# A change to a kernel

A Trainium2 kernel in Tile for eight cores. Each change is traced through the code before it is run; then its result is given, and at the end why.

## The inputs

From the reference program:

~~~python
D_MODEL = 1024
BATCH = 1
SEQ = 1024
DEPTH = 1
CHUNK = 64
EPS = 1e-6
SB_HEADS = 8
SB_HEAD_DIM = 64
SB_WIDTH = SB_HEADS * SB_HEAD_DIM
SB_BLOCK = 128
DN_HEADS = 4
DN_HEAD_DIM = 128
DN_WIDTH = DN_HEADS * DN_HEAD_DIM
CONV_WIDTH = 4
DN_CHUNK = CHUNK
ADA_SCALE = 0.3
IN_SIZES = [SB_WIDTH] * 4 + [DN_WIDTH] * 4 + [DN_HEADS] * 2 + [D_MODEL] * 2
IN_COLS = sum(IN_SIZES)
IN_SPLITS = [int(s) for s in np.cumsum(IN_SIZES)[:-1]]
kernel_name = "hybrid_stickbreak_gated_deltanet_block"
_drawn_inputs = setup_float32
def setup_float32(seed: int = 0) -> dict:
    key = jax.random.key(0)
    ks = jax.random.split(key, 16)
    f32 = jnp.float32
    D = D_MODEL
    nrm = lambda k, shape, s: jax.random.normal(k, shape, f32) * s
    dt = jnp.exp(jax.random.uniform(ks[10], (DEPTH, DN_HEADS), f32, math.log(1e-3), math.log(1e-1)))
    return {
        "x": nrm(ks[0], (BATCH, SEQ, D), 1.0),
        "c": nrm(ks[1], (BATCH, D), 1.0),
        "ada_w": nrm(ks[2], (DEPTH, D, 3 * D), ADA_SCALE * D ** -0.5),
        "ada_b": nrm(ks[3], (DEPTH, 3 * D), 0.02),
        "norm_g": 1.0 + nrm(ks[4], (DEPTH, D), 0.02),
        "w_in": nrm(ks[5], (DEPTH, D, IN_COLS), D ** -0.5),
        "sb_q_g": 1.0 + nrm(ks[6], (DEPTH, SB_HEAD_DIM), 0.02),
        "sb_k_g": 1.0 + nrm(ks[7], (DEPTH, SB_HEAD_DIM), 0.02),
        "conv_w": nrm(ks[8], (DEPTH, CONV_WIDTH, 3 * DN_WIDTH), CONV_WIDTH ** -0.5),
        "dn_a_log": jnp.log(jax.random.uniform(ks[9], (DEPTH, DN_HEADS), f32, 1.0, 16.0)),
        "dn_dt_bias": dt + jnp.log(-jnp.expm1(-dt)),
        "dn_norm_g": 1.0 + nrm(ks[11], (DEPTH, DN_HEAD_DIM), 0.02),
        "w_branch_sb": nrm(ks[12], (DEPTH, SB_WIDTH, D), SB_WIDTH ** -0.5),
        "w_branch_dn": nrm(ks[13], (DEPTH, DN_WIDTH, D), DN_WIDTH ** -0.5),
        "w_out": nrm(ks[14], (DEPTH, D, D), D ** -0.5),
    }
def setup_float32(seed=0):
    import zlib
    import numpy as np
    out = dict(_drawn_inputs(seed))
    spreads = {}
    factors = {'ada_b': 6.337,
     'norm_g': 8.0,
     'sb_q_g': 8.0,
     'sb_k_g': 8.0,
     'dn_a_log': 6.049,
     'dn_dt_bias': 2.745,
     'dn_norm_g': 8.0}
    for name, (base, spread) in spreads.items():
        noise = np.random.default_rng([zlib.crc32(name.encode()), seed]).standard_normal(out[name].shape)
        drawn = base * np.exp(spread * noise) if base else spread * noise
        out[name] = __import__('jax').numpy.asarray(drawn.astype(out[name].dtype))
    for name, factor in factors.items():
        out[name] = (out[name] * factor).astype(out[name].dtype)
    return out
def setup_inputs():
    return {k: jnp.asarray(v).astype(jnp.bfloat16) for k, v in setup_float32(0).items()}
~~~

## The kernel

This version passes the check below. Parts that the changes do not touch are left out, as marked.

~~~python
import random
import numpy as np
import ml_dtypes
import concourse.bass as bass
from concourse import mybir
from concourse.libnrt import PhysicalAddress, get_dma_mask_from_physical, logical_to_physical_core_id
F32 = mybir.dt.float32
BF = mybir.dt.bfloat16
AF = mybir.ActivationFunctionType
OP = mybir.AluOpType
AX = mybir.AxisListType
GROUPS = [list(range(8))]
P = 128
def input_shard_spec():
    ax = ("core_a", "core_b", "hbm")
# ... lines 16 to 86 stand in the diff
    masks = []
    for l in range(7):
        b = 1 << l
        same = (i[:, None] // (2 * b)) == (i[None, :] // (2 * b))
        low = ((i[:, None] // b) % 2 == 1) & ((i[None, :] // b) % 2 == 0)
        masks.append((same & low).astype(np.float32))
# ... lines 93 to 104 left out
def kernel(tc, ins, outs):
# ... lines 106 to 113 left out
    cbf_d = nc.inline_tensor(cbf, name="cbf")
    cf_d = nc.inline_tensor(cf, name="cf32")
# ... lines 116 to 129 stand in the diff
        SP = mybir.EngineType.SP
        PE = mybir.EngineType.PE
        DVE = mybir.EngineType.DVE
# ... lines 133 to 151 left out
        xt = [T([P, 1024], BF, f"xt{i}") for i in range(4)]
# ... lines 153 to 189 left out
        onesb = cb[:, P:2 * P]
# ... lines 191 to 211 left out
        hm = T([P, 8, 516], BF, "hm")
# ... lines 213 to 224 left out
        def prange(m, pst, xs, dst, base, dve=1):
            tp = pst([P, 2, 512], BF, name="tp")
            for kk_ in range(2):
                k = 2 * m + kk_
                for q in range(4):
                    nc.tensor.transpose(tp[:, kk_, q * P:(q + 1) * P], xs[q][:, k * P:(k + 1) * P], ident)
            for kk_ in range(2):
                k = 2 * m + kk_
                if kk_ == 0 or m == 3:
                    nc.vector.tensor_scalar(out=dst[:, k, base:base + 512], in0=tp[:, kk_, :], scalar1=mod[:, 1, k:k + 1],
                                            scalar2=mod[:, 0, k:k + 1], op0=OP.mult, op1=OP.add)
                else:
                    nc.scalar.activation(dst[:, k, base:base + 512], tp[:, kk_, :], AF.Identity, scale=mod[:, 1, k:k + 1], bias=mod[:, 0, k:k + 1])
        xhh = T([3, 1024], BF, "xhh")
        gqk = T([64, 1], F32, "gqk")
        gb = T([P, 1024], F32, "gb")
# ... lines 241 to 252 left out
        eg = T([P, 512], F32, "eg")
# ... lines 254 to 265 left out
        be = T([P, 4], F32, "be")
# ... lines 267 to 269 left out
        rqs = T([P, 8], F32, "rqs")
        vzf = T([P, 8, P], BF, "vzf")
# ... lines 272 to 278 stand in the diff
        ng = sm1T[:, 0:8]
        ce = T([P, 8], F32, "ce")
        nc.scalar.activation(ce[:], sm1T[:, 8:16], AF.Exp, scale=-1.0)
        nc.vector.tensor_scalar_add(ce[:], ce[:], 1.0)
        nc.vector.reciprocal(ce[:], ce[:])
# ... lines 284 to 290 stand in the diff
        mloc = T([P, 3], F32, "mloc")
        nc.vector.tensor_tensor(out=mloc[:], in0=mp[:], in1=sm1T[:, 16:19], op=OP.add)
        mall = T([P, 8, 3], F32, "mall")
        gather(mall[:], mloc[:], **AGP)
# ... lines 295 to 304 stand in the diff
        sqstat(0, 2)
        sqstat(0, 3)
        rstd(0, 4)
        for i in (0, 1, 3):
            nc.vector.tensor_scalar_mul(xt[i][:], xt[i][:], rs[:, i:i + 1])
        nc.scalar.activation(xt[2][:], xt[2][:], AF.Identity, scale=rs[:, 2:3])
        junkh = wk.tile([3, 1024], BF, name="junkh", tag="w", bufs=2)
# ... lines 312 to 315 left out
        nc.vector.tensor_copy(smT[:], smq[:, 0:15])
        dg = T([P, 12, P], BF, "dg")
        for s in (1, 0, 2):
            for j in range(4):
# ... lines 320 to 332 stand in the diff
            nc.vector.tensor_copy(zf[:, 2 * g:2 * g + 2, :], fr["zb", g][:])
        def f_ba():
            ba = zf[:, :, 128:136]
            nc.vector.tensor_copy(beta[:], ba[:, :, bass.ds(head, 1)].rearrange("p c o -> p (c o)"))
            nc.vector.tensor_copy(av[:], ba[:, :, bass.ds(head + 4, 1)].rearrange("p c o -> p (c o)"))
# ... lines 338 to 353 left out
        def f_beta():
# ... lines 355 to 361 stand in the diff
        def f_hh():
            nc.vector.tensor_tensor(out=hh[:], in0=fr["tph"][:, :, 0:3], in1=mod[:, 3, :].unsqueeze(2).broadcast_to([P, 8, 3]), op=OP.mult)
# ... lines 364 to 370 stand in the diff
            if s == 2:
                nc.scalar.copy(pT[s][:, 4:516], pps[s][:])
# ... lines 373 to 385 stand in the diff
        def act_t(s):
            sg = wk.tile([P, 512], F32, name="sgc", tag="t512", bufs=3)
            nc.scalar.activation(sg[:], pps[s][:], AF.Tanh, scale=0.5)
            sgs_[s] = sg
        def act_m(s):
            nc.vector.scalar_tensor_tensor(out=cT[s][:], in0=sgs_[s][:], scalar=1.0, in1=pps[s][:], op0=OP.add, op1=OP.mult)
        trlf = trl[:].rearrange("p c i -> p (c i)")
        def f_trl():
# ... lines 394 to 411 stand in the diff
            nc.vector.tensor_scalar_add(rk[:], fr["kqn"][:], 4e-6)
# ... lines 413 to 419 stand in the diff
            fr["sgz"] = wk.tile([P, 4, P], F32, name="sgz", tag="t512", bufs=3)
            nc.scalar.activation(fr["sgz"][:], zf[:, :, 0:128], AF.Tanh, scale=0.5)
        M = T([P, 4, P], BF, "M")
        def f_m(c):
            nc.vector.scalar_tensor_tensor(out=M[:, c, :], in0=fr["kk"][:, c, :], scalar=bb[:, c:c + 1], in1=E[:, c, :], op0=OP.mult, op1=OP.mult)
        sbs = {}
        hv = hall[:].rearrange("p (h q) k i -> p q k h i", q=2)
        def proj_pieces(q):
# ... lines 428 to 434 stand in the diff
            def sq():
# ... lines 436 to 444 stand in the diff
                nc.scalar.copy(qS[:, q * 512:q * 512 + 512], v["qk"][64:128, :])
            def lns():
                v["rks"] = wk.tile([64, 512], F32, name="rks", tag="t512", bufs=3)
                v["rqt"] = wk.tile([P, 4], F32, name="rqt")
                nc.scalar.activation(v["rks"][:], v["kns"][:], AF.Ln, bias=eps[0:64])
                nc.scalar.activation(v["rqt"][:], v["qns"][:], AF.Ln, bias=eps[:])
# ... lines 451 to 453 left out
            def kfin():
                nc.vector.tensor_scalar_mul(rqs[:, q * 4:q * 4 + 4], v["rqt"][:], -0.125)
# ... lines 456 to 462 stand in the diff
                nc.scalar.copy(vzf[:, q * 4:q * 4 + 4, :], v["vz"][:])
            return dict(qk=qk, sq=sq, kn=kn, qcopy=qcopy, lns=lns, exps=exps, kfin=kfin, vz=vz, vcopy=vcopy)
        osb = T([P, 8, 64], BF, "osb")
        sgm = T([P, 16, P], BF, "sgm")
        st = {}
        kpb = [T([P, 1025], F32, f"kp{i}") for i in range(3)]
        for i in range(3):
# ... lines 470 to 476 stand in the diff
            st[j, "wtp"] = wtp
        def p_wc(j, a):
            e = min(a + 4, j + 1)
# ... lines 480 to 486 stand in the diff
        def p_os(j):
            nc.vector.tensor_mul(osb[:, (j % 4) * 2 + j // 4, :], st[j, "ov"][:], zS[:, j, :])
        dgt = T([P, 8, P], BF, "dgt")
# ... lines 490 to 502 stand in the diff
        wbs = T([P, 4, 1024], BF, "wbs")
        wb2, wo = [None], [None, None]
# ... lines 505 to 507 left out
        def load_wo(g):
# ... lines 509 to 516 stand in the diff
            gather(hall[:].rearrange("p r k i -> p r (k i)"), hw[:].rearrange("p k i -> p (k i)"), **AGP)
            gated_loads()
        add("hw", "DVE", 0.45, lambda: nc.vector.tensor_copy(hw[:], hm[:, :, bass.ds(head * 128 + 4, 128)]), bias=99)
# ... lines 520 to 522 left out
        add("tph", "PE", 0.25, f_tph, deps=["xhh"], alloc=("W", "tph"))
        add("hh", "DVE", 0.25, f_hh, deps=["tph", "modh"], uses=["tph"])
# ... lines 525 to 562 left out
        G2 = [P, 2, P]
        idb = ident.unsqueeze(1).broadcast_to(G2)
        Tm, Um, Ys, tl = [None, None], [None, None], [None, None], {}
# ... lines 566 to 571 left out
            add(f"B0{g}", "DVE", 0.2, lambda g=g: b_0(g), deps=[f"M{2 * g}", f"M{2 * g + 1}"])
# ... lines 573 to 579 stand in the diff
            Um[g] = wk.tile(G2, BF, name="Um", tag=f"Um{g}")
            nc.vector.tensor_tensor(out=Um[g][:], in0=idb, in1=tl["b0", g][:], op=OP.subtract)
        def t_0(g):
            Tm[g] = wk.tile(G2, BF, name="Tm", tag=f"Tm{g}")
            nc.vector.tensor_tensor(out=Tm[g][:], in0=idb, in1=B[0][:, 2 * g:2 * g + 2, :], op=OP.subtract)
        def y_c(l, g):
            Ys[g] = wk.tile(G2, BF, name="Y", tag=f"Y{g}")
# ... lines 587 to 595 left out
        for g in range(2):
# ... lines 597 to 599 left out
            for l in range(1, 7):
# ... lines 601 to 606 left out
                if l < 6:
                    add(f"tm{l}{g}", "PE", 2 * U1, lambda l=l, g=g: mm2(("t", l, g), lambda c: Ys[g][:, c, :], lambda c: Tm[g][:, c, :]),
                        deps=[f"Y{l}{g}", f"T{l - 1}{g}", f"um{l}{g}"], alloc=("A", f"t{l}{g}"))
                    add(f"T{l}{g}", "DVE", 0.34, lambda l=l, g=g: t_a(l, g), deps=[f"tm{l}{g}"], uses=[f"t{l}{g}"])
                    last.append(f"tm{l}{g}")
                add(f"U{l}{g}", "DVE", 0.34, lambda l=l, g=g: u_a(l, g), deps=[f"um{l}{g}"], uses=[f"u{l}{g}"])
        kv = T([P, 4, 2, P], BF, "kv", tag="xt3")
# ... lines 614 to 620 stand in the diff
            return lambda c: t_[:, c * P:(c + 1) * P]
# ... lines 622 to 624 left out
        add("be", "DVE", 0.08, lambda: nc.vector.scalar_tensor_tensor(out=be[:], in0=ec[:, 0, :], scalar=-1.0, in1=bb[:], op0=OP.mult, op1=OP.mult), deps=["ec", "bb"])
        add("zs2", "DVE", 0.6, lambda: nc.vector.scalar_tensor_tensor(out=zs[:], in0=fr["sgz"][:], scalar=1.0, in1=zf[:, :, 0:128], op0=OP.add, op1=OP.mult), deps=["sgz"], uses=["sgz"])
# ... lines 627 to 631 left out
        add("ktm", "PE", 4 * U1, lambda: tr4("ktp", c4(kT)), deps=["m1"], alloc=("A", "ktp"))
        add("kv0", "DVE", 0.6, lambda: nc.vector.tensor_tensor(out=kv[:, :, 0, :], in0=tl["ktp"][:], in1=bc(be[:]), op=OP.mult), deps=["ktm", "be"], uses=["ktp"])
        add("Kt", "DVE", 0.6, lambda: nc.vector.tensor_tensor(out=Kt[:], in0=tl["ktp"][:], in1=bc(ec[:, 1, :]), op=OP.mult), deps=["ktm", "ec"], uses=["ktp"])
        add("vtm", "PE", 4 * U1, lambda: tr4("vtp", c4(vT)), deps=["m2"], alloc=("A", "vtp"))
        add("kv1", "DVE", 0.6, lambda: nc.vector.tensor_tensor(out=kv[:, :, 1, :], in0=tl["vtp"][:], in1=bc(br[:]), op=OP.mult), deps=["vtm", "br"], uses=["vtp"])
        add("etm", "PE", 4 * U1, lambda: tr4("etp", lambda c: Em[:, c, :]), deps=["Em"], alloc=("A", "etp"))
        def f_ets():
            tl["ETs"] = T([P, 512], BF, "ETs", tag="B0")
# ... lines 640 to 659 stand in the diff
        add("rq0", "DVE", 0.08, lambda: nc.vector.tensor_scalar_add(rq[:], tl["qn"][:], 4e-6), deps=["qnm"], uses=["qn"])
        add("rq1", "POOL", 1.0, lambda: nc.gpsimd.tensor_tensor(out=rq[:], in0=rq[:], in1=mhalf[:, 0:4], op=OP.pow), deps=["rq0"])
# ... lines 662 to 668 left out
        WU = T([P, 4, 2, P], BF, "WU", tag="xt2")
# ... lines 670 to 680 stand in the diff
                nc.tensor.matmul(tl["ba", g][:, 0, c, :], WU[:, h_, 0, :], Kt[:, h_, :], start=True, stop=False)
                nc.tensor.matmul(tl["ba", g][:, 0, c, :], ident, dgl[:, h_, :], start=False, stop=True)
        S = [None] * 5
        def f_s1():
            S[1] = T([P, P], BF, "S1")
            nc.scalar.copy(S[1][:], tl["ba", 0][:, 1, 0, :])
        dgl = T([P, 4, P], BF, "dgl")
        add("dgl", "POOL", 1.1, lambda: nc.gpsimd.tensor_tensor(out=dgl[:], in0=ident.unsqueeze(1).broadcast_to([P, 4, P]), in1=bc(ec[:, 2, :]), op=OP.mult), deps=["ec"])
        def f_at(g):
            if g == 0:
                nc.vector.tensor_copy(AT[:, 0:2, :], tl["ba", 0][:, 0])
# ... lines 692 to 697 left out
        for g in range(2):
            add(f"wpm{g}", "PE", 4 * U1, lambda g=g: f_wp(g), deps=[f"U6{g}", "kv0", "kv1"], alloc=("A", f"wp{g}"))
            if g == 0:
                add("WU0", "ACT", 0.5, lambda: nc.scalar.copy(WU[:, 0:2], tl["wp", 0][:]), deps=["wpm0"], uses=["wp0"])
            else:
                add("WU1", "DVE", 0.6, lambda: nc.vector.tensor_copy(WU[:, 2:4], tl["wp", 1][:]), deps=["wpm1"], uses=["wp1"])
            add(f"bam{g}", "PE", 6 * U1, lambda g=g: f_ba(g), deps=[f"WU{g}", "Kt", "dgl"], alloc=("A", f"ba{g}"))
        add("S1", "ACT", 0.25, f_s1, deps=["bam0"], uses=["ba0"])
        for g in range(2):
            add(f"AT{g}", "ACT" if g else "DVE", 0.33, lambda g=g: f_at(g), deps=[f"bam{g}"], uses=[f"ba{g}"])
        add("Bc0", "ACT", 0.4, lambda: f_bc(0), deps=["bam0", "egm", "gps", "S1"], uses=["ba0"])
# ... lines 709 to 715 stand in the diff
            nc.vector.tensor_tensor(out=S[c + 1][:], in0=tl["s", c][:], in1=tl["Bc"][:, c, :], op=OP.add)
        for c in range(1, 4):
            add(f"sm{c}", "PE", U1, lambda c=c: f_sp(("s", c), AT[:, c, :], S[c][:]), deps=[f"AT{c // 2}", f"S{c}"], alloc=("A", f"s{c}"))
# ... lines 719 to 725 stand in the diff
        add("Qh", "DVE", 0.62, lambda: nc.vector.tensor_tensor(out=Qh[:].rearrange("p c i -> p (c i)"), in0=qe[:], in1=tl["qp"][:].rearrange("p c i -> p (c i)"), op=OP.add),
            deps=["qpm", "qe"], uses=["qp"])
# ... lines 728 to 733 left out
        def f_dn(c):
# ... lines 735 to 741 stand in the diff
            osq = wk.tile([P, P], F32, name="osq")
# ... lines 743 to 745 left out
        for c in range(4):
            if c < 3:
                add(f"dm{c}", "PE", U1, lambda c=c: f_sp(("d", c), AT[:, c, :], D[c][:]), deps=[f"D{c}", f"AT{c // 2}"], alloc=("A", f"d{c}"))
# ... lines 749 to 755 left out
        add("fo1", "POOL", 1.0, lambda: nc.gpsimd.tensor_tensor(out=fo[:], in0=fo[:], in1=mhalf[:, 0:4], op=OP.pow), deps=["fo0"])
# ... lines 757 to 762 left out
        ydT = T([P, 8, P], BF, "ydT", tag="xt1")
# ... lines 764 to 774 stand in the diff
        add("dtm", "PE", 8 * U1, f_dt, deps=["rdn"], alloc=("A", "dtp"))
        add("dT", "DVE", 0.45, lambda: nc.vector.tensor_scalar_mul(dT[:], tl["dtp"][:], smT[:, 14:15]), deps=["dtm"], uses=["dtp"])
        for ct in range(8):
            g, c = ct // 4, ct % 4
            add(f"yd{ct}", "PE", 4 * U1, lambda ct=ct: d_y(ct), deps=["dT"] + ([f"yd{ct - 1}"] if ct else []), uses=[f"ydp{g}"] if c else [], alloc=None if c else ("A", f"ydp{g}"))
            if c == 3:
                add(f"ydT{g}", "DVE", 0.62, lambda g=g: nc.vector.tensor_tensor(out=ydT[:, 4 * g:4 * g + 4, :], in0=tl["yd", g][:], in1=sgm[:, 8 + 4 * g:12 + 4 * g, :], op=OP.mult),
                    deps=[f"yd{ct}", f"sgm{2 + g}"], uses=[f"ydp{g}"])
        for q in range(2):
            p_ = proj_pieces(q)
            for k in range(4):
# ... lines 786 to 792 stand in the diff
            add(f"lns{q}", "ACT", 0.7, p_["lns"], deps=[f"kn{q}", "Tln"], uses=[f"kns{q}", f"qns{q}"], alloc=("t512", f"rks{q}"))
            add(f"exps{q}", "ACT", 0.65, p_["exps"], deps=[f"lns{q}"], uses=[f"rks{q}"])
            add(f"kf{q}", "DVE", 0.75, p_["kfin"], deps=[f"exps{q}", "gqk"], uses=[f"qk{q}", f"rks{q}"])
            add(f"vc{q}", "ACT", 0.5, p_["vcopy"], deps=[f"vz{q}3"], uses=[f"vz{q}"])
# ... lines 797 to 804 left out
        def f_sgs():
            tl["sgs"] = wk.tile([P, 8, 64], F32, name="sgs", tag="t512", bufs=3)
            nc.scalar.activation(tl["sgs"][:], vzf[:, :, 64:128], AF.Sigmoid)
        add("sgs", "ACT", 0.5, f_sgs, deps=["Tsig", "vc0", "vc1"], alloc=("t512", "sgs"))
        add("zS", "POOL", 1.1, lambda: nc.gpsimd.tensor_tensor(out=zS[:], in0=vzf[:, :, 64:128], in1=tl["sgs"][:], op=OP.mult), deps=["sgs"], uses=["sgs"])
        kpn = [0]
        def b_z(j, a):
            n = P * (j + 1)
            m = min(512, n - a)
# ... lines 814 to 820 stand in the diff
            n = P * (j + 1)
            m = min(512, n - a)
            nc.scalar.activation(st[j][:, 1024 - n + a:1024 - n + a + m], st[j, a][:, 0:m], AF.Sigmoid, scale=rqs[:, j:j + 1])
        def b_scan(j, hi, lo):
            kp = st[j]
            o = 1024 - P * (j + 1)
            nc.vector.tensor_tensor_scan(out=kp[:, o + lo:o + hi][:, ::-1], data0=kp[:, o + lo:o + hi][:, ::-1], data1=sbmask[:, o + lo:o + hi][:, ::-1],
                                         initial=kp[:, o + hi:o + hi + 1], op0=OP.mult, op1=OP.max)
        def b_w(j):
            n = P * (j + 1)
            kp, o = st[j], 1024 - n
            st[j, "w"] = wk.tile([P, 1024], BF, name="w", tag="w")
            nc.gpsimd.tensor_tensor(out=st[j, "w"][:, 0:n], in0=kp[:, o + 1:1025], in1=kp[:, o:1024], op=OP.subtract)
        for j in range(7, -1, -1):
# ... lines 835 to 843 left out
            for hi in range(n, 0, -256):
                lo = max(0, hi - 256)
# ... lines 846 to 849 left out
            add(f"wt{j}", "PE", (j + 1) * U1 * 1.3, lambda j=j: p_wt(j), deps=[f"w{j}"], uses=[f"wk{j}"], alloc=("W", f"wtp{j}"), alloc2=("wT", f"wTk{j}"))
            ws = []
            for a in range(0, j + 1, 4):
                ws.append(f"wc{j}{a}")
                add(ws[-1], "ACT", 0.1 + min(4, j + 1 - a) * 0.09, lambda j=j, a=a: p_wc(j, a), deps=[f"wt{j}"], uses=[f"wtp{j}", f"wTk{j}"])
            add(f"ov{j}", "PE", (j + 1) * U1, lambda j=j: p_ov(j), deps=ws + ["vc0", "vc1"], uses=[f"wTk{j}"], alloc=("A", f"ov{j}"))
            add(f"os{j}", "DVE", 0.16, lambda j=j: p_os(j), deps=[f"ov{j}", "zS"], uses=[f"ov{j}"])
# ... lines 857 to 875 stand in the diff
        add("sT", "ACT", 0.45, lambda: nc.scalar.copy(sT[:], tl["stp"][:]), deps=["stm"], uses=["stp"])
        for ct in range(8):
            g, c = ct // 4, ct % 4
            add(f"ys{ct}", "PE", 4 * U1, lambda ct=ct: s_y(ct), deps=["sT"] + ([f"ys{ct - 1}"] if ct else []), uses=[f"ysp{g}"] if c else [], alloc=None if c else ("A", f"ysp{g}"))
            if c == 3:
                add(f"ysT{g}", "DVE", 0.62, lambda g=g: nc.vector.tensor_tensor(out=ysT[:, 4 * g:4 * g + 4, :], in0=tl["ys", g][:], in1=sgm[:, 4 * g:4 * g + 4, :], op=OP.mult),
                    deps=[f"ys{ct}", f"sgm{g}"], uses=[f"ysp{g}"])
                add(f"yT{g}", "DVE", 0.35, lambda g=g: nc.vector.tensor_tensor(out=ysT[:, 4 * g:4 * g + 4, :], in0=ysT[:, 4 * g:4 * g + 4, :], in1=ydT[:, 4 * g:4 * g + 4, :], op=OP.add),
                    deps=[f"ysT{g}", f"ydT{g}"])
# ... lines 885 to 891 stand in the diff
            tl["tmp", n] = wk.tile([P, 256], F32, name="tmp", tag="t512", bufs=3)
            nc.vector.tensor_tensor(out=tl["tmp", n][:], in0=tl["fp", n][:], in1=gb[:, 256 * n:256 * n + 256], op=OP.mult)
        for n in range(4):
            for k in (0, 4):
                add(f"fp{n}{k}", "PE", 8 * U1, lambda n=n, k=k: f_fp(n, k), deps=["wo1", f"yT{k // 4}"] + ([f"fp{n}0"] if k else []), uses=[f"fpp{n}"] if k else [],
                    alloc=None if k else ("A", f"fpp{n}"))
            add(f"tmp{n}", "DVE", 0.37, lambda n=n: f_tmp(n), deps=[f"fp{n}4", f"gb{n // 2}"], uses=[f"fpp{n}"], alloc=("t512", f"tmpk{n}"))
# ... lines 899 to 906 stand in the diff
        def physical(logical, node):
# ... lines 908 to 923 left out
~~~

## The check

Each version is built for the chip and then run in the instruction-level simulator with its race detector on. The run must end, and the outputs must be finite and agree with the reference within bounds. A version can fail by a data race, a semaphore race, a deadlock, NaN or inf, wrong values, a read of memory that it has not written, or a refusal by the build. The simulator fills memory that was never written with NaN and refuses most reads of bytes that still belong to an earlier tile. Tile gives a tile its slot at its first write; tiles of one tag take their slots in the order in which the code first writes them, while other ready work may be reordered; a deadlock over slots is found when the kernel is built.

## Change 1, to the kernel above

~~~diff
--- before.py
+++ after.py
@@ -16,71 +16,104 @@
     return {"ada_w": (None, None, ax), "ada_b": (None, ax)}
 class _Plan:
     LAT = 0.25
-    def __init__(self, bufs, start, seed=200842, noise=4.0, hold=8.0):
+    def __init__(self, bufs, start, seeds=(), hold=4.0):
         self.bufs, self.start, self.t, self.used = bufs, start, {}, {}
-        self.rng, self.noise, self.hold = random.Random(seed), noise, hold
-    def add(self, name, eng, dur, fn, deps=(), uses=(), alloc=None, alloc2=None, ready=0.0, bias=0.0):
+        self.seeds, self.hold = seeds, hold
+    def add(self, name, eng, dur, fn, deps=(), uses=(), alloc=None, alloc2=None, ready=0.0, bias=0.0, spare=0):
         assert name not in self.t, name
         alloc = [a for a in (alloc, alloc2) if a]
         uses = tuple(uses) + tuple(a[1] for a in alloc)
-        self.t[name] = dict(n=name, e=eng, d=dur, f=fn, deps=tuple(deps), al=alloc, r=ready, b=bias)
+        ps = [k for tag, k in alloc if tag in "AZWC"]
+        sl = [(tag, k) for tag, k in alloc if tag not in "AZWC"]
+        self.t[name] = dict(n=name, e=eng, d=dur, f=fn, deps=tuple(deps), ps=ps, sl=sl, u=uses, r=ready, b=bias, sp=spare)
         for u in uses:
             self.used.setdefault(u, []).append(name)
-    def run(self, held):
-        T_, succ, indeg = self.t, {n: [] for n in self.t}, {}
+    def prepare(self):
+        T_ = self.t
+        self.succ = {n: [] for n in T_}
         for n, t in T_.items():
             for d in t["deps"]:
-                succ[d].append(n)
+                self.succ[d].append(n)
         prio = {}
         def pr(n):
             if n not in prio:
-                prio[n] = T_[n]["d"] + max([pr(m) + (self.LAT if T_[m]["e"] != T_[n]["e"] else 0) for m in succ[n]], default=0.0)
+                prio[n] = T_[n]["d"] + max([pr(m) + (self.LAT if T_[m]["e"] != T_[n]["e"] else 0) for m in self.succ[n]], default=0.0)
             return prio[n]
-        for n in T_:
+        psum = {k for t in T_.values() for k in t["ps"]}
+        for n, t in T_.items():
             pr(n)
-        psum = {k for t in T_.values() for tag, k in t["al"] if tag in "AZWC"}
-        for n in T_:
-            if any(n in self.used[k] for k in psum) and T_[n]["e"] != "PE":
-                prio[n] += self.hold
-            prio[n] += self.noise * self.rng.random()
-        order = {k: list(v) for k, v in held.items()}
-        free, end, out = {}, {}, []
-        left = dict(T_)
-        def est(t):
-            at = max(t["r"], free.get(t["e"], self.start.get(t["e"], 0.0)))
-            for d in t["deps"]:
-                if d not in end:
-                    return None
-                at = max(at, end[d] + (self.LAT if T_[d]["e"] != t["e"] else 0))
-            for tag, _ in t["al"]:
-                L = order.setdefault(tag, [])
-                nb = self.bufs[tag]
-                if len(L) >= nb:
-                    us = self.used.get(L[-nb], ())
-                    if any(u not in end for u in us):
-                        return None
-                    at = max([at] + [end[u] + self.LAT for u in us])
-            return at
-        while left:
-            best = {}
-            for n, t in left.items():
-                a = est(t)
-                if a is not None:
-                    best.setdefault(t["e"], []).append((a, n))
-            assert best, sorted(left)
-            e_, c = min(best.items(), key=lambda kv: min(kv[1])[0])
-            lo = min(c)[0]
-            a, n = max(((a, n) for a, n in c if a <= lo + 0.12), key=lambda an: prio[an[1]] + T_[an[1]]["b"])
-            t = left.pop(n)
-            for tag, key in t["al"]:
-                order[tag].append(key)
-            end[n] = a + t["d"]
-            free[t["e"]] = end[n]
+        for n, t in T_.items():
+            prio[n] += t["b"] + (self.hold if t["e"] != "PE" and any(u in psum for u in t["u"]) else 0.0)
+        self.base = prio
+    def order(self):
+        T_, LAT, bufs = self.t, self.LAT, self.bufs
+        prio = dict(self.base)
+        names = list(T_)
+        for sd in self.seeds:
+            rng = random.Random(sd)
+            for _ in range(rng.choice((1, 2, 4, 12, 40, 300))):
+                prio[rng.choice(names)] += rng.gauss(0.0, 4.0)
+        todo = {n: len(t["deps"]) for n, t in T_.items()}
+        dep_t = {n: t["r"] for n, t in T_.items()}
+        users = {u: len(v) for u, v in self.used.items()}
+        u_end = {u: 0.0 for u in self.used}
+        bank = [0.0] * 8
+        where, order, out, end = {}, {}, [], {}
+        free = dict(self.start)
+        ready = [n for n in T_ if not todo[n]]
+        while ready:
+            bt = sorted((f, b) for b, f in enumerate(bank) if f is not None)
+            best, cand = None, []
+            for n in ready:
+                t = T_[n]
+                at = max(dep_t[n], free.get(t["e"], 0.0))
+                k = len(t["ps"])
+                if k:
+                    k += t["sp"]
+                    if len(bt) < k:
+                        continue
+                    at = max(at, bt[k - 1][0])
+                ok = True
+                for tag, _ in t["sl"]:
+                    L = order.get(tag, ())
+                    if len(L) >= bufs[tag]:
+                        u = L[-bufs[tag]]
+                        if users[u]:
+                            ok = False
+                            break
+                        at = max(at, u_end[u] + LAT)
+                if ok:
+                    cand.append((at, n))
+                    if best is None or at < best[0]:
+                        best = (at, t["e"])
+            if best is None:
+                return None
+            a, n = max(((a, n) for a, n in cand if a <= best[0] + 0.12 and T_[n]["e"] == best[1]), key=lambda an: prio[an[1]])
+            t = T_[n]
+            t["banks"] = []
+            for key in t["ps"]:
+                f = max(f for f in bt if f[0] <= a)
+                bt.remove(f)
+                bank[f[1]] = None
+                where[key] = f[1]
+                t["banks"].append(f[1])
+            for tag, key in t["sl"]:
+                order.setdefault(tag, []).append(key)
+            e = end[n] = free[t["e"]] = a + t["d"]
+            for u in t["u"]:
+                users[u] -= 1
+                u_end[u] = max(u_end[u], e)
+                if not users[u] and u in where:
+                    bank[where[u]] = u_end[u] + LAT
+            ready.remove(n)
+            for m in self.succ[n]:
+                todo[m] -= 1
+                dep_t[m] = max(dep_t[m], e + (LAT if T_[m]["e"] != t["e"] else 0.0))
+                if not todo[m]:
+                    ready.append(m)
             out.append((a, n))
         self.end = end
-        for a, n in out:
-            T_[n]["f"]()
-        return out
+        return out if len(out) == len(T_) else None
 def _consts():
     i = np.arange(P)
     ident = (i[:, None] == i[None, :]).astype(np.float32)
@@ -116,14 +149,10 @@
     NB = cbf.shape[1]
     with tc.sbuf_pool(name="sb", bufs=1) as sb, tc.sbuf_pool(name="wk", bufs=2) as wk, \
             tc.psum_pool(name="ps", bufs=1) as psp:
-        def psA(shape, dt=F32, name="ps"):
-            return psp.tile(shape, dt, tag="bankA", bufs=4, name=name)
-        def psZ(shape, dt=F32, name="ps"):
-            return psp.tile(shape, dt, tag="bankZ", bufs=2, name=name)
-        def psW(shape, dt=F32, name="ps"):
-            return psp.tile(shape, dt, tag="bankW", bufs=1, name=name)
-        def psC(shape, dt=F32, name="ps"):
-            return psp.tile(shape, dt, tag="bankC", bufs=1, name=name)
+        banks, psn = [], [0]
+        def ps(shape, dt=F32, name="ps"):
+            psn[0] += 1
+            return psp.tile(shape, dt, tag=f"ps{psn[0]}", name=name, offset=2048 * (banks.pop(0) if banks else psn[0] % 8))
         def T(shape, dt, name, tag=None):
             return sb.tile(shape, dt, name=name, tag=tag or name)
         ACT = mybir.EngineType.Activation
@@ -272,7 +301,7 @@
         def bc(a):
             return a.unsqueeze(2).broadcast_to([P, 4, P])
         nc.scalar.preload_act_table_set("natural_log_exp_and_others")
-        smp = psA([P, 20], BF)
+        smp = ps([P, 20], BF)
         nc.tensor.transpose(smp[:, 0:19], sm1[:], ident[0:19, 0:19])
         sm1T = T([P, 19], F32, "sm1T")
         nc.vector.tensor_copy(sm1T[:], smp[:, 0:19])
@@ -284,7 +313,7 @@
         scb = T([P, 8], BF, "scb")
         nc.vector.tensor_mul(scb[:], ce[:], sm1T[:, 8:16])
         sqstat(1, 1)
-        mp = psA([P, 3])
+        mp = ps([P, 3])
         for j in range(3):
             for k in range(8):
                 nc.tensor.matmul(mp[:, j:j + 1], ada[:, k, j * P:(j + 1) * P], scb[:, k:k + 1], start=(k == 0), stop=(k == 7))
@@ -295,10 +324,10 @@
         mcol = mall[:].rearrange("p r f -> p (r f)")
         nc.vector.tensor_copy(wzb[0:1, 0, 0:1], mloc[0:1, 0:1])
         late_loads()
-        warm = psA([P, 384], name="warm")
+        warm = ps([P, 384], name="warm")
         for k in range(12):
             nc.tensor.matmul(warm[:], ident, ada[:, k % 8, :], start=True, stop=True)
-        smq = psC([P, 16], BF)
+        smq = ps([P, 16], BF)
         nc.tensor.transpose(smq[:, 0:15], sm[:], ident[0:15, 0:15])
         smT = T([P, 15], F32, "smT")
         sqstat(0, 0)
@@ -320,13 +349,13 @@
                 n = 3 * j + s
                 nc.gpsimd.tensor_scalar(out=dg[:, n, :], in0=ident, scalar1=smT[:, n:n + 1], scalar2=0.0, op0=OP.mult, op1=OP.add)
         for m in range(4):
-            prange(m, psA, xt[0:4], hm, 4)
+            prange(m, ps, xt[0:4], hm, 4)
         nc.gpsimd.tensor_copy(adf[:], adt[:])
         pps, sgs_, fr = {}, {}, {}
         def f_zb(c):
             g = c // 2
             if c % 2 == 0:
-                fr["zb", g] = psZ([P, 2, 136], name="zb")
+                fr["zb", g] = ps([P, 2, 136], name="zb")
             for k in range(8):
                 nc.tensor.matmul(fr["zb", g][:, c % 2, :], hm[:, k, 4 + P * c:4 + P * (c + 1)], wzb[:, k, :], start=(k == 0), stop=(k == 7))
         def f_zf(g):
@@ -355,7 +384,7 @@
             nc.vector.tensor_scalar_add(beta[:], beta[:], 1.0)
             nc.vector.reciprocal(beta[:], beta[:])
         def f_tph():
-            fr["tph"] = psW([P, 8, 4], BF)
+            fr["tph"] = ps([P, 8, 4], BF)
             for k in range(8):
                 nc.tensor.transpose(fr["tph"][:, k, 0:3], xhh[:, k * P:(k + 1) * P], ident[0:3, 0:3])
         hh = T([P, 8, 3], F32, "hh")
@@ -364,7 +393,7 @@
             nc.vector.tensor_tensor(out=hm[:, :, 1:4], in0=hh[:], in1=mod[:, 2, :].unsqueeze(2).broadcast_to([P, 8, 3]), op=OP.add)
         def proj(s, k0):
             if k0 == 0:
-                pps[s] = psA([P, 512])
+                pps[s] = ps([P, 512])
             for k in range(k0, k0 + 4):
                 nc.tensor.matmul(pps[s][:], wdn[:, k, s, :], hm[:, k, 4:516], start=(k == 0), stop=(k == 7))
         def pcopy(s):
@@ -373,13 +402,13 @@
             else:
                 nc.vector.tensor_copy(pT[s][:, 4:516], pps[s][:])
         def halo_mm(s):
-            fr["halo", s] = psC([P, 4])
+            fr["halo", s] = ps([P, 4])
             for k in range(8):
                 nc.tensor.matmul(fr["halo", s][:, 0:3], wdn[:, k, s, :], hm[:, k, 1:4], start=(k == 0), stop=(k == 7))
         def hcopy(s):
             nc.vector.tensor_copy(pT[s][:, 1:4], fr["halo", s][:, 0:3])
         def conv(s):
-            cp = psA([P, 512])
+            cp = ps([P, 512])
             for j in range(4):
                 nc.tensor.matmul(cp[:], dg[:, 3 * j + s, :], pT[s][:, 1 + j:513 + j], start=(j == 0), stop=(j == 3))
             pps[s] = cp
@@ -394,18 +423,18 @@
             for c in range(4):
                 nc.vector.tensor_scalar_mul(trl[:, c, :], trif, ld[:, c:c + 1])
         def f_gps():
-            fr["gps"] = psA([P, 4, P], name="gps")
+            fr["gps"] = ps([P, 4, P], name="gps")
             for c in range(4):
                 nc.tensor.matmul(fr["gps"][:, c, :], trl[:, c, :], strf, start=True, stop=True)
         def f_sqk():
             fr["sqk"] = wk.tile([P, 512], BF, name="sqk", tag="b512", bufs=3)
             nc.vector.tensor_tensor(out=fr["sqk"][:], in0=kT[:], in1=kT[:], op=OP.mult)
         def f_kqn():
-            fr["kqn"] = psW([P, 4], name="kqn")
+            fr["kqn"] = ps([P, 4], name="kqn")
             for c in range(4):
                 nc.tensor.matmul(fr["kqn"][:, c:c + 1], fr["sqk"][:, c * P:(c + 1) * P], onesb[:, 0:1], start=True, stop=True)
         def f_kk():
-            fr["kk"] = psA([P, 4, P], name="kk")
+            fr["kk"] = ps([P, 4, P], name="kk")
             for c in range(4):
                 nc.tensor.matmul(fr["kk"][:, c, :], kT[:, c * P:(c + 1) * P], kT[:, c * P:(c + 1) * P], start=True, stop=True)
         def f_bb():
@@ -413,7 +442,7 @@
             nc.vector.reciprocal(bb[:], rk[:])
             nc.vector.tensor_mul(bb[:], bb[:], beta[:])
         def f_gcol():
-            fr["gcol"] = psC([P, 3, 4], name="gcol")
+            fr["gcol"] = ps([P, 3, 4], name="gcol")
             for n, m_ in enumerate((trif, strf, onef)):
                 nc.tensor.matmul(fr["gcol"][:, n, :], m_, ld[:], start=True, stop=True)
         def f_sgz():
@@ -428,7 +457,7 @@
             v = {}
             def qk(k0):
                 if k0 == 0:
-                    v["qk3"] = psZ([P, 4, P], name="qk")
+                    v["qk3"] = ps([P, 4, P], name="qk")
                     v["qk"] = v["qk3"][:].rearrange("p h i -> p (h i)")
                 for k in range(k0, k0 + 2):
                     nc.tensor.matmul(v["qk3"][:], wsb[:, k, 0:2, :].rearrange("p a c -> p (a c)"), hv[:, q, k], start=(k == 0), stop=(k == 7))
@@ -436,9 +465,9 @@
                 v["sqs"] = wk.tile([P, 512], BF, name="sqs", tag="b512", bufs=3)
                 nc.scalar.activation(v["sqs"][:], v["qk"], AF.Square)
             def kn():
-                v["kns"] = psA([64, 512], name="kns")
+                v["kns"] = ps([64, 512], name="kns")
                 nc.tensor.matmul(v["kns"][:], selk, v["sqs"][:], start=True, stop=True)
-                v["qns"] = psW([P, 4], name="qns")
+                v["qns"] = ps([P, 4], name="qns")
                 for c in range(4):
                     nc.tensor.matmul(v["qns"][:, c:c + 1], v["sqs"][:, c * P:(c + 1) * P], selq, start=True, stop=True)
             def qcopy():
@@ -456,7 +485,7 @@
                 nc.vector.scalar_tensor_tensor(out=kS[:, q * 512:q * 512 + 512], in0=v["qk"][0:64, :], scalar=gqk[:], in1=v["rks"][:], op0=OP.mult, op1=OP.mult)
             def vz(c):
                 if c == 0:
-                    v["vz"] = psC([P, 4, P], name="vz")
+                    v["vz"] = ps([P, 4, P], name="vz")
                 for k in range(8):
                     nc.tensor.matmul(v["vz"][:, c, :], hall[:, 2 * c + q, k, :], wsb[:, k, 2:4, :].rearrange("p a c -> p (a c)"), start=(k == 0), stop=(k == 7))
             def vcopy():
@@ -470,7 +499,7 @@
             nc.gpsimd.memset(kpb[i][:, 1024:1025], 1.0)
         def p_wt(j):
             w = st[j, "w"]
-            wtp = psW([P, 8, P], BF, name="wtp")
+            wtp = ps([P, 8, P], BF, name="wtp")
             for b in range(j + 1):
                 nc.tensor.transpose(wtp[:, b, :], w[:, b * P:(b + 1) * P], ident)
             st[j, "wT"] = wk.tile([P, 8, P], BF, name="wT")
@@ -480,7 +509,7 @@
             nc.scalar.copy(st[j, "wT"][:, a:e, :], st[j, "wtp"][:, a:e, :])
         def p_ov(j):
             wT = st[j, "wT"]
-            ov = psA([P, 64], name="ov")
+            ov = ps([P, 64], name="ov")
             for b in range(j + 1):
                 nc.tensor.matmul(ov[:], wT[:, b, :], vzf[:, b, 0:64], start=(b == 0), stop=(b == j))
             st[j, "ov"] = ov
@@ -490,13 +519,13 @@
         nc.gpsimd.tensor_tensor(out=dgt[:], in0=ident.unsqueeze(1).broadcast_to([P, 8, P]), in1=mcol[:, 16:24].unsqueeze(2).broadcast_to([P, 8, P]), op=OP.mult)
         def p_gbm(n):
             dgf = dgt[:].rearrange("p k i -> p (k i)")
-            sbs["gb"] = psC([P, 512], name="gbp")
+            sbs["gb"] = ps([P, 512], name="gbp")
             nc.tensor.matmul(sbs["gb"][:], onesb, dgf[:, 512 * n:512 * n + 512], start=True, stop=True)
         def p_gbc(n):
             nc.scalar.copy(gb[:, 512 * n:512 * n + 512], sbs["gb"][:])
         def p_mg(g, c):
             if c == 0:
-                sbs["mg"] = psC([P, 4, P], name="mg")
+                sbs["mg"] = ps([P, 4, P], name="mg")
             mg = sbs["mg"]
             for k in range(8):
                 nc.tensor.matmul(mg[:, c, :], wm[g][:, k, c * P:(c + 1) * P], hw[:, k, :], start=(k == 0), stop=(k == 7))
@@ -509,8 +538,8 @@
             wo[g] = T([P, 4, 1024], BF, f"wo{g}", tag="hall" if g else "hm")
             nc.sync.dma_start(out=wo[g][:], in_=ins["w_out"][0][512 * g:512 * g + 512].rearrange("(a p) n -> p a n", p=P))
         U1 = 0.066
-        pl = _Plan({"A": 4, "Z": 2, "W": 1, "C": 1, "kp": 3, "w": 2, "wT": 2, "t512": 3, "b512": 3},
-                   {"PE": 16.2, "DVE": 16.6, "ACT": 16.2, "POOL": 17.0}, seed=200842, noise=4.0, hold=8.0)
+        pl = _Plan({"kp": 3, "w": 2, "wT": 2, "t512": 3, "b512": 3},
+                   {"PE": 16.2, "DVE": 16.6, "ACT": 16.2, "POOL": 17.0}, seeds=(786205, 753833, 549323, 879306, 187781, 680984, 677967, 656040, 196443, 616909, 146592, 862331, 57206, 638827, 897221, 194334, 609167, 782736, 186005, 98336, 463905, 588271, 970069, 293704, 184125, 643365, 2100, 919742, 872863, 407060, 793896, 262578, 139801, 970334, 948898, 398313, 786592, 243904, 464364, 736886, 701279, 462230, 345289, 814881, 104399))
         add = pl.add
         held = {}
         def f_hall():
@@ -573,7 +602,7 @@
         for l in range(1, 7):
             add(f"B{l}", "POOL", 1.1, lambda l=l: b_l(l), deps=[f"B{l - 1}"] if l > 1 else [f"M{c}" for c in range(4)])
         def mm2(key, lhs, rhs):
-            tl[key] = psA(G2, name="inv")
+            tl[key] = ps(G2, name="inv")
             for c in range(2):
                 nc.tensor.matmul(tl[key][:, c, :], lhs(c), rhs(c), start=True, stop=True)
         def u_0(g):
@@ -614,7 +643,7 @@
         Kt = T([P, 4, P], BF, "Kt")
         inT = T([P, 4, P], BF, "inT")
         def tr4(key, src):
-            tl[key] = psA([P, 4, P], BF, name=key)
+            tl[key] = ps([P, 4, P], BF, name=key)
             for c in range(4):
                 nc.tensor.transpose(tl[key][:, c, :], src(c), ident)
         def c4(t_):
@@ -640,20 +669,20 @@
             nc.scalar.copy(tl["ETs"][:].rearrange("p (c i) -> p c i", i=P), tl["etp"][:])
         add("ETs", "ACT", 0.5, f_ets, deps=["etm", "b0m0", "b0m1", "T00", "T01", "B1"], uses=["etp"])
         def f_kq():
-            tl["kq"] = psA([P, 4, P], name="kq")
+            tl["kq"] = ps([P, 4, P], name="kq")
             for c in range(4):
                 nc.tensor.matmul(tl["kq"][:, c, :], kT[:, c * P:(c + 1) * P], qT[:, c * P:(c + 1) * P], start=True, stop=True)
         add("kqm", "PE", 4 * U1, f_kq, deps=["m0", "m1"], alloc=("A", "kq"))
         add("inT", "DVE", 0.62, lambda: nc.vector.tensor_tensor(out=inT[:], in0=tl["kq"][:], in1=tl["ETs"][:].rearrange("p (c i) -> p c i", i=P), op=OP.mult),
             deps=["kqm", "ETs"], uses=["kq"])
         def f_eg():
-            tl["eg"] = psA([P, 512], name="egp")
+            tl["eg"] = ps([P, 512], name="egp")
             nc.tensor.matmul(tl["eg"][:], onef, trlf, start=True, stop=True)
         add("egm", "PE", 0.95, f_eg, deps=["trl"], alloc=("A", "egp"))
         add("eg", "ACT", 0.53, lambda: nc.scalar.activation(eg[:], tl["eg"][:], AF.Exp), deps=["egm", "Tln"], uses=["egp"])
         add("qe", "POOL", 1.1, lambda: nc.gpsimd.tensor_tensor(out=qe[:], in0=qT[:], in1=eg[:], op=OP.mult), deps=["eg", "m0"])
         def f_qn():
-            tl["qn"] = psA([P, 4], name="qn_")
+            tl["qn"] = ps([P, 4], name="qn_")
             for c in range(4):
                 nc.tensor.matmul(tl["qn"][:, c:c + 1], tl["sqq"][:, c * P:(c + 1) * P], onesb[:, 0:1], start=True, stop=True)
         add("qnm", "PE", 0.15, f_qn, deps=["sqq"], uses=["sqq"], alloc=("A", "qn"))
@@ -670,11 +699,11 @@
         AT = T([P, 4, P], BF, "AT")
         Qh = T([P, 4, P], BF, "Qh")
         def f_wp(g):
-            tl["wp", g] = psA([P, 2, 2, P], name="wp")
+            tl["wp", g] = ps([P, 2, 2, P], name="wp")
             for c in range(2):
                 nc.tensor.matmul(tl["wp", g][:, c], Um[g][:, c, :], kv[:, 2 * g + c], start=True, stop=True)
         def f_ba(g):
-            tl["ba", g] = psA([P, 2, 2, P], name="bap")
+            tl["ba", g] = ps([P, 2, 2, P], name="bap")
             for c in range(2):
                 h_ = 2 * g + c
                 nc.tensor.matmul(tl["ba", g][:, 1, c, :], Kt[:, h_, :], WU[:, h_, 1, :], start=True, stop=True)
@@ -709,7 +738,7 @@
         add("Bc1", "ACT", 0.4, lambda: f_bc(1), deps=["bam1", "Bc0"], uses=["ba1"])
         sall = T([P, 8, P], BF, "sall")
         def f_sp(key, a, b):
-            tl[key] = psA([P, P], name="sp")
+            tl[key] = ps([P, P], name="sp")
             nc.tensor.matmul(tl[key][:], a, b, start=True, stop=True)
         def f_sn(c):
             S[c + 1] = T([P, P], BF, f"S{c + 1}")
@@ -719,7 +748,7 @@
             add(f"S{c + 1}", "DVE", 0.2, lambda c=c: f_sn(c), deps=[f"sm{c}", f"Bc{c // 2}"], uses=[f"s{c}"])
         add("sall", "CC", 2.2, lambda: gather(sall[:], S[4][:], **AGP), deps=["S4"])
         def f_qp():
-            tl["qp"] = psA([P, 4, P], name="qp")
+            tl["qp"] = ps([P, 4, P], name="qp")
             for c in range(4):
                 nc.tensor.matmul(tl["qp"][:, c, :], WU[:, c, 0, :], inT[:, c, :], start=True, stop=True)
         add("qpm", "PE", 4 * U1, f_qp, deps=["WU0", "WU1", "inT"], alloc=("A", "qp"))
@@ -735,7 +764,7 @@
             nc.vector.tensor_tensor(out=D[c + 1][:], in0=tl["d", c][:], in1=tl["Bc"][:, c, :], op=OP.add)
         def f_oc(c):
             if c == 0:
-                tl["op"] = psC([P, 4, P], name="op_")
+                tl["op"] = ps([P, 4, P], name="op_")
             nc.tensor.matmul(tl["op"][:, c, :], inT[:, c, :], WU[:, c, 1, :], start=True, stop=False)
             nc.tensor.matmul(tl["op"][:, c, :], Qh[:, c, :], D[c][:], start=False, stop=True)
         def f_osq(c):
@@ -764,11 +793,11 @@
         def d_y(ct):
             g, c = ct // 4, ct % 4
             if c == 0:
-                tl["yd", g] = psA([P, 4, P], name="ydp")
+                tl["yd", g] = ps([P, 4, P], name="ydp")
             for h in range(4):
                 nc.tensor.matmul(tl["yd", g][:, c, :], wb2[0][:, h, ct * P:(ct + 1) * P], dT[:, h, :], start=(h == 0), stop=(h == 3))
         def f_dt():
-            tl["dtp"] = psA([P, 4, P], name="dtp")
+            tl["dtp"] = ps([P, 4, P], name="dtp")
             for h in range(4):
                 for q in range(2):
                     nc.tensor.matmul(tl["dtp"][:, h, :], rdn[:, (2 * h + q) * P:(2 * h + q + 1) * P], ident, start=(q == 0), stop=(q == 1))
@@ -786,7 +815,7 @@
                 add(f"qk{q}{k}", "PE", 8 * U1, lambda p_=p_, k=k: p_["qk"](2 * k), deps=["hall"] + ([f"qk{q}{k - 1}"] if k else []), uses=[f"qk{q}"] if k else [],
                     alloc=None if k else ("Z", f"qk{q}"))
                 add(f"vz{q}{k}", "PE", 8 * U1, lambda p_=p_, k=k: p_["vz"](k), deps=["hall"] + ([f"vz{q}{k - 1}"] if k else []), uses=[f"vz{q}"] if k else [],
-                    alloc=None if k else ("C", f"vz{q}"))
+                    alloc=None if k else ("C", f"vz{q}"), spare=2)
             add(f"sq{q}", "ACT", 0.55, p_["sq"], deps=[f"qk{q}3"], uses=[f"qk{q}"], alloc=("b512", f"sqs{q}"))
             add(f"kn{q}", "PE", 0.45, p_["kn"], deps=[f"sq{q}"], uses=[f"sqs{q}"], alloc=("A", f"kns{q}"), alloc2=("W", f"qns{q}"))
             add(f"qc{q}", "ACT", 0.5, p_["qcopy"], deps=[f"qk{q}3"], uses=[f"qk{q}"])
@@ -814,7 +843,7 @@
             if a == 0:
                 st[j] = kpb[kpn[0] % 3]
                 kpn[0] += 1
-            z = psZ([P, 512], name="z")
+            z = ps([P, 512], name="z")
             st[j, a] = z
             nc.tensor.matmul(z[:, 0:m], qS[:, j * P:(j + 1) * P], kS[:, a:a + m], start=True, stop=True)
         def b_sg(j, a):
@@ -857,19 +886,19 @@
         rsb = T([P, 512], BF, "rsb")
         add("rsb", "CC", 2.0, lambda: gather(rsb[:], osb[:].rearrange("p a b -> p (a b)"), **A2A), deps=[f"os{j}" for j in range(8)])
         for g in range(2):
-            add(f"gbm{g}", "PE", 4 * U1, lambda g=g: p_gbm(g), alloc=("C", f"gbp{g}"))
+            add(f"gbm{g}", "PE", 4 * U1, lambda g=g: p_gbm(g), alloc=("C", f"gbp{g}"), spare=2)
             add(f"gb{g}", "ACT", 0.5, lambda g=g: p_gbc(g), deps=[f"gbm{g}"], uses=[f"gbp{g}"])
         for i, g in enumerate((2, 3, 0, 1)):
             for c in range(4):
                 add(f"mg{g}{c}", "PE", 8 * U1, lambda g=g, c=c: p_mg(g, c), deps=[f"mg{g}{c - 1}"] if c else [], uses=[f"mgp{g}"] if c else [],
-                    alloc=None if c else ("C", f"mgp{g}"), ready=37.5 + 3.3 * i)
+                    alloc=None if c else ("C", f"mgp{g}"), spare=2, ready=37.5 + 3.3 * i)
             add(f"sgm{g}", "ACT", 0.5, lambda g=g: nc.scalar.activation(sgm[:, 4 * g:4 * g + 4, :], sbs["mg"][:], AF.Sigmoid), deps=[f"mg{g}3", "Tsig"], uses=[f"mgp{g}"])
         sT = T([P, 4, P], BF, "sT")
         ysT = T([P, 8, P], BF, "ysT", tag="xt0")
         def s_y(ct):
             g, c = ct // 4, ct % 4
             if c == 0:
-                tl["ys", g] = psA([P, 4, P], name="ysp")
+                tl["ys", g] = ps([P, 4, P], name="ysp")
             for a in range(4):
                 nc.tensor.matmul(tl["ys", g][:, c, :], wbs[:, a, ct * P:(ct + 1) * P], sT[:, a, :], start=(a == 0), stop=(a == 3))
         add("stm", "PE", 4 * U1, lambda: tr4("stp", lambda a: rsb[:, P * a:P * a + P]), deps=["rsb"], alloc=("A", "stp"))
@@ -885,7 +914,7 @@
         fin = [T([P, 256], BF, f"fin{n}") for n in range(4)]
         def f_fp(n, k0):
             if k0 == 0:
-                tl["fp", n] = psA([P, 256], name="fp")
+                tl["fp", n] = ps([P, 256], name="fp")
             for k in range(k0, k0 + 4):
                 nc.tensor.matmul(tl["fp", n][:], ysT[:, k, :], wo[k // 4][:, k % 4, 256 * n:256 * n + 256], start=(k == 0), stop=(k == 7))
         def f_tmp(n):
@@ -899,8 +928,13 @@
             add(f"fin{n}", "DVE", 0.33, lambda n=n: nc.vector.tensor_tensor(out=fin[n][:], in0=tl["tmp", n][:], in1=x8[:, 256 * n:256 * n + 256], op=OP.add),
                 deps=[f"tmp{n}"], uses=[f"tmpk{n}"])
             add(f"st{n}", "OUT", 1.6, lambda: None, deps=[f"fin{n}"] + ([f"st{n - 1}"] if n else []))
-        for a, n in pl.run(held):
-            print("PLAN %.1f %s %s" % (a, pl.t[n]["e"], n))
+        def emit(t):
+            banks[:] = t["banks"]
+            t["f"]()
+            assert not banks, t["n"]
+        pl.prepare()
+        for a, n in pl.order():
+            emit(pl.t[n])
         region.__exit__(None, None, None)
         ov_ = out[0].rearrange("(q h p) d -> p q h d", p=P, q=2)
         every = [T([P, 8, 256], BF, f"every{n}", tag=f"wm{n}") for n in range(4)]
~~~

### Trace

1. Hunks in order.
   - `_Plan`: the constructor loses `seed`/`noise`, gains `seeds`, `hold=4.0` and `spare`. `run` splits into `prepare` and `order`. PSUM keys become `ps` and other tags `sl`. Eight entries of `bank` replace the limits A 4, Z 2, W 1, C 1.
   - Pools: `psA/psZ/psW/psC` become one `ps`, with tag `ps{n}` and `offset=2048 * bank`.
   - Front code (`smp`, `mp`, `warm`, `smq`, `prange`): renamed allocator.
   - All bodies from `f_zb` to `f_fp`: renamed allocator, same shapes.
   - `pl = _Plan(...)`: only kp, w, wT, t512 and b512 keep bounds; 45 seeds.
   - `vz`, `gbm` and `mg` get `spare=2`.
   - Tail: `emit` fills `banks`, calls the body and asserts that the list is empty.

2. Front tiles. `banks` is empty, so the bank is `psn[0] % 8`: `smp` 1, `mp` 2, `warm` 3, `smq` 4, and the four `tp` tiles 5, 6, 7, 0. Each bank is used once. The plan starts with `bank = [0.0] * 8`, so its first tiles reuse these bytes. Is an old reader still pending? All readers shown (`smT`, `sm1T`, `mloc`, the `prange` evacuations) are emitted before `emit` begins, so program order puts them first and Tile's dependency tracking can order the reuse. How the builder treats `offset` with a fresh tag is not visible.

3. Sizes. `[P, 4, P]` F32 is 4*128*4 = 2048 bytes, exactly one bank. `[P, 8, P]` BF is 8*128*2 = 2048. `G2` F32 is 1024. `[P, 2, 2, P]` F32 is 2048. `zb` is 2*136*4 = 1088. No tile crosses into the next offset, which also respects the Trainium skill's PSUM page: one matmul output stays in one bank.

4. Do the popped banks match the calls? `kn` has `alloc=("A", kns)` and `alloc2=("W", qns)`: two keys, two `ps` calls, in that order. `p_wt` has `("W", wtp)` and `("wT", wTk)`: `"wT" in "AZWC"` is False, so one key and one call. `qk` allocates at k = 0 only, and so does its call. `mg`, `vz`, `yd`, `ys` and `fp` follow the same pattern. `assert not banks` would catch a surplus. This place holds.

5. Can the planner hand out a live bank? A chosen bank becomes `None` and is restored only by `if not users[u] and u in where: bank[where[u]] = u_end[u] + LAT`. Trip for `ba0`: users bam0, S1, AT0, Bc0, so the count goes 4, 3, 2, 1, 0 and the bank returns after the last. `qk0`: the four pieces, sq0, qc0 and kf0 all declare it. With `spare=2`, `len(bt) < 3` refuses the task, and `bt[2][0]` bounds `at`, so the `max(... if f[0] <= a)` pick always exists. Since emission follows this order, an earlier tile's listed readers stand ahead of the new owner.

6. Accumulation groups. Two open groups in one bank and quadrant would lose partial sums under the skill's `first_mm` rule. Distinct live tiles have distinct banks by step 5, and inside one tile the columns run one group after another. No new interleaving arises there.

7. The old limits also ordered tasks. Which Python names lean on that? `zb`, `halo`, `yd`, `ys`, `fp`, `wp`, `ba`, `s` and `d` are keyed by index. `pps[s]` is one name per s; its consumers' deps lie partly in left-out lines. Two names are not keyed: `sbs["gb"]` and `sbs["mg"]`.

8. `sbs["gb"]`. `p_gbm(n)` runs `sbs["gb"] = ps([P, 512], name="gbp")`, and `p_gbc(n)` runs `nc.scalar.copy(gb[:, 512 * n:512 * n + 512], sbs["gb"][:])`. Tasks: `gbm0` and `gbm1` have no deps; `gb0` depends only on `gbm0`, `gb1` only on `gbm1`. Formerly tag C had one slot: `gbm1` could not be planned until every user of `gbp0`, including `gb0`, was in `end`. Now `gbm1` needs only three free banks.
   Run it: `gbm0` at time a ends at a + 0.264. `gb0` is possible on ACT at a + 0.264 + 0.25 = a + 0.514. `gbm1` is possible on PE at a + 0.264. The planner takes the smallest `at`, so unless other PE work or a bank shortage intervenes, the emission is gbm0, gbm1, gb0, gb1. Then `gb0` copies the second tile, and both halves of `gb` hold columns 512 to 1023 of the gate row.

9. Does anything close it? `spare=2` only asks for spare banks; with eight it allows two such tiles together. No dep names `gb0` from `gbm1`. The seeds shift priorities, so the order is fixed but cannot be derived by hand. The fault is possible, not shown certain.

10. `sbs["mg"]`. `p_mg` sets `sbs["mg"]` at c = 0 and every later c reads that name. `mg30` has no dep on `mg23` or `sgm2`; its only delay is `ready` 40.8 against 37.5. `sgm2` also waits for `Tsig`. Before its perturbation `mg30` carries four pieces of remaining path, so it can outrank `mg22`. If `mg30` is planned before `sgm2`, `sgm2` reads group 3's tile, and later pieces of group 2 land in it. Four groups give three chances, again with C's single slot gone.

11. Symptom. The wrong tile is written and its read follows the write for `gb`, so no NaN and no race arise: Tile orders what the code names. `f_tmp` multiplies by `gb[:, 256 * n:...]`, so output columns 0 to 511 would carry foreign gates. For `mg` a mixed group also gives finite, wrong gates, or unwritten columns if a reader precedes later pieces.

12. SBUF tags keep their bounds through `sl`, so slot order there holds. `held` is no longer passed; it was the empty `{}` printed after `add = pl.add`.

13. Weighing. Bank assignment holds by step 5. The exposed places are the unkeyed `sbs["gb"]` and `sbs["mg"]`, whose order came only from the removed one-slot tag. Several tile pairs must all stay separated by luck of the plan; a swap gives finite wrong gates. The forecast is wrong values, with real doubt because the drawn order may happen to separate them.

Verdict before the run: it gives wrong values (chance of passing: 45 in 100).

### Result

The version deadlocked.

~~~text
concourse.bass_interp.DeadlockException: Deadlock detected!
Tile wtp_1346 (needed by I-1347, InstMatmult from kernel.py::504) is waiting for a slot of tag 'ps117' of pool 'ps' (bufs=1); live tiles on the bytes of that tag's free slots: mg_1080.
If tiles on the same bytes must be live at the same time, give one of them other bytes, for example with offset= or a larger ring window.
Core 0, ins I-1349, InstMatmult from kernel.py::531 deadlocked waiting for instruction I-1347, InstMatmult from kernel.py::504 to start in instruction I-1349
Core 0, ins I-1350, InstMatmult from kernel.py::531 deadlocked waiting for instruction I-1349, InstMatmult from kernel.py::531 to start in instruction I-1350
Core 0, ins I-1351, InstMatmult from kernel.py::531 deadlocked waiting for instruction I-1350, InstMatmult from kernel.py::531 to start in instruction I-1351
Core 0, ins I-1357, InstTensorCopy from kernel.py::509 deadlocked waiting for instruction I-1347, InstMatmult from kernel.py::504 to complete in instruction I-1357
Core 0, ins I-1358, InstTensorCopy from kernel.py::525 deadlocked waiting for instruction I-1357, InstTensorCopy from /opt
~~~

## Trying a fix

Step 10 found it: the unkeyed `sbs["mg"]`. Rebound by another group, it sends later pieces (I-1349 to I-1351, line 531) into mg_1080 after the planner gave that bank to wtp_1346. I-1347 awaits the release of mg_1080, which awaits matmuls behind I-1347 on PE. Step 8's `sbs["gb"]` needs a key too.

~~~diff
--- before.py
+++ after.py
@@ -520,12 +520,12 @@
         def p_gbm(n):
             dgf = dgt[:].rearrange("p k i -> p (k i)")
-            sbs["gb"] = ps([P, 512], name="gbp")
-            nc.tensor.matmul(sbs["gb"][:], onesb, dgf[:, 512 * n:512 * n + 512], start=True, stop=True)
+            sbs["gb", n] = ps([P, 512], name="gbp")
+            nc.tensor.matmul(sbs["gb", n][:], onesb, dgf[:, 512 * n:512 * n + 512], start=True, stop=True)
         def p_gbc(n):
-            nc.scalar.copy(gb[:, 512 * n:512 * n + 512], sbs["gb"][:])
+            nc.scalar.copy(gb[:, 512 * n:512 * n + 512], sbs["gb", n][:])
         def p_mg(g, c):
             if c == 0:
-                sbs["mg"] = ps([P, 4, P], name="mg")
-            mg = sbs["mg"]
+                sbs["mg", g] = ps([P, 4, P], name="mg")
+            mg = sbs["mg", g]
             for k in range(8):
                 nc.tensor.matmul(mg[:, c, :], wm[g][:, k, c * P:(c + 1) * P], hw[:, k, :], start=(k == 0), stop=(k == 7))
@@ -893,5 +893,5 @@
                 add(f"mg{g}{c}", "PE", 8 * U1, lambda g=g, c=c: p_mg(g, c), deps=[f"mg{g}{c - 1}"] if c else [], uses=[f"mgp{g}"] if c else [],
                     alloc=None if c else ("C", f"mgp{g}"), spare=2, ready=37.5 + 3.3 * i)
-            add(f"sgm{g}", "ACT", 0.5, lambda g=g: nc.scalar.activation(sgm[:, 4 * g:4 * g + 4, :], sbs["mg"][:], AF.Sigmoid), deps=[f"mg{g}3", "Tsig"], uses=[f"mgp{g}"])
+            add(f"sgm{g}", "ACT", 0.5, lambda g=g: nc.scalar.activation(sgm[:, 4 * g:4 * g + 4, :], sbs["mg", g][:], AF.Sigmoid), deps=[f"mg{g}3", "Tsig"], uses=[f"mgp{g}"])
         sT = T([P, 4, P], BF, "sT")
         ysT = T([P, 8, P], BF, "ysT", tag="xt0")
~~~

With the keys, every piece and reader touches the tile whose bank the planner tracks under `mgp{g}` or `gbp{g}`, so a bank is handed on only after its last declared use in emission order. The patch adds no tile, task or byte, and the plan stays the same. The remaining risk is a use missing from a declaration, or another shared name, in left-out lines, which this deadlock could have hidden. The printed ones match, so a pass is likely. Chance of passing: 88 in 100.

The patched version passed the check.

The pass confirms that keyed tile names cure the deadlock; the patched version was not run on a chip. The patch adds no ordering and gives up neither overlap nor any part of the change, since the plan does not depend on the names. The `gb` key was not run alone, so the run does not prove that `gb0` and `gb1` had read a wrong tile. The printed lines show no other place to mend.

## Why change 1 failed

In a `manual_schedule` region, a tile's bank may go to another tile, first written on a listed engine, only after the last access to the first on that engine has been emitted. The rule follows from the region, in which each listed engine issues its instructions in the order emitted, and from Tile, which releases a tile after its last real access; `order` frees a bank by declared users. Under the old plan, tag C's single slot kept the next `mg` or `gb` tile from being made before all users of the earlier one had been planned, so one shared name sufficed.

On a chip. The build stops while the instructions are being ordered, so no program exists and nothing reaches a chip.

The trace in hindsight. Step 5 went wrong: "an earlier tile's listed readers stand ahead of the new owner". It trusted `uses=[f"mgp{g}"]` to list the accesses of the group's tile and did not ask which tile `sbs["mg"]` names at emission. Step 10 found that later pieces of group 2 land in the newer tile, but step 11 followed only values and step 13 kept "Bank assignment holds by step 5". Step 6 leaned on the same ground with "Distinct live tiles have distinct banks by step 5". Step 1 also misplaced a detail: `spare` is an argument of `add`, not of the constructor, and `hold` was there before with 8.0.

Joining steps 5 and 10 gives the deadlock, and such a cycle stops the build before any value is compared. Which tasks interleave depends on the plan's order, which was not worked out by hand.

The `gb` suspicion of steps 8 and 9 is the same naming fault. The message names one copy into `gb`, I-1358 from line 525, but only as waiting for I-1357, so whether the halves of `gb` were swapped was not seen. The patched version keys both names.

To carry over. When a change lets a planner hold several tiles of a kind that had one slot, check that each tile's Python name is keyed as the planner's lifetime is. A shared name can make the planner free a bank that a later-emitted body still touches.
